# A change to a kernel

A Trainium2 kernel in raw Bass. Each change is traced through the code before it is run; then its result is given, and at the end why.

## The inputs

From the reference program:

~~~python
D_MODEL = 1024
BATCH = 1
SEQ = 256
DEPTH = 2
DEC_BATCH = 8
DEC_SEQ = 1
PAST_LEN = 1024
PAGE_SIZE = 128
N_EVEN = (DEPTH + 1) // 2
N_ODD = DEPTH // 2
H_A = 8
HD_A = 64
GDN_CONV = 4
GDN_CHUNK = 64
H_B = 8
DK_B = 64
DV_B = 64
HGRN_CHUNK = 32
H_C = 8
HD_C = 64
MOBA_BLOCK = 256
MOBA_TOPK = 3
MOBA_QBLOCK = 64
N_BUCKETS = 32
MAX_DISTANCE = 128
S5_GROUPS = 32
S5_GROUP_CH = 16
S5_STATE = 64
N_MEM = 256
MEM_H = 4
MEM_HD = 128
D_FF = 2816
FFN_CONV = 3
EPS = 1e-6
EV_IN = 4 * H_A * HD_A + 2 * H_A + H_B * (2 * DK_B + 2 * DV_B)
OD_IN = 3 * H_C * HD_C + S5_GROUPS * S5_GROUP_CH
EV_OUT = H_A * HD_A + H_B * DV_B
OD_OUT = H_C * HD_C + S5_GROUPS * S5_GROUP_CH
kernel_name = 'hybrid_gdn_hgrn2_moba_s5_decoder_step'
~~~

The reference program's inputs, by name, type and shape:

~~~text
x_prompt: float32 [1, 256, 1024]
x_sample: float32 [8, 1, 1024]
state_gdn_conv: float32 [1, 8, 3, 1536]
state_gdn: float32 [1, 8, 8, 64, 64]
state_hgrn: float32 [1, 8, 8, 64, 64]
cache_moba_k: float32 [1, 80, 128, 8, 64]
cache_moba_v: float32 [1, 80, 128, 8, 64]
state_s5_re: float32 [1, 8, 32, 64]
state_s5_im: float32 [1, 8, 32, 64]
cache_mem_k: float32 [2, 8, 256, 4, 128]
cache_mem_v: float32 [2, 8, 256, 4, 128]
state_ffn_conv: float32 [2, 8, 2, 2816]
page_table: int32 [8, 8]
mem_prompt: float32 [1, 256, 1024]
rel_bias: float32 [32, 8]
hgrn_lb_raw: float32 [3, 512]
norm_mix: float32 [2, 1024]
norm_mem: float32 [2, 1024]
norm_memkv: float32 [2, 1024]
norm_ffn: float32 [2, 1024]
mem_wq: float32 [2, 1024, 512]
mem_wkv: float32 [2, 1024, 1024]
mem_gq: float32 [2, 128]
mem_gk: float32 [2, 128]
mem_wo: float32 [2, 512, 1024]
ffn_w_gu: float32 [2, 1024, 5632]
ffn_conv_w: float32 [2, 3, 2816]
ffn_conv_b: float32 [2, 2816]
ffn_w_down: float32 [2, 2816, 1024]
ev_w_in: float32 [1, 1024, 4112]
ev_w_out: float32 [1, 1024, 1024]
gdn_conv_w: float32 [1, 4, 1536]
gdn_A_log: float32 [1, 8]
gdn_dt_bias: float32 [1, 8]
gdn_norm: float32 [1, 64]
hgrn_norm: float32 [1, 64]
od_w_in: float32 [1, 1024, 2048]
od_w_out: float32 [1, 1024, 1024]
moba_gq: float32 [1, 64]
moba_gk: float32 [1, 64]
s5_A_re: float32 [1, 32, 64]
s5_A_im: float32 [1, 32, 64]
s5_log_dt: float32 [1, 32]
s5_B_re: float32 [1, 32, 64, 16]
s5_B_im: float32 [1, 32, 64, 16]
s5_C_re: float32 [1, 32, 16, 64]
s5_C_im: float32 [1, 32, 16, 64]
s5_D: float32 [1, 32, 16]
s5_glu_w: float32 [1, 512, 1024]
~~~

## The kernel

This version passes the check below. Parts that the changes do not touch are left out, as marked.

~~~python
import math
from contextlib import ExitStack
import numpy as np
import concourse.bass as bass
from concourse import mybir
F32 = mybir.dt.float32
I32 = mybir.dt.int32
R32 = mybir.dt.float32r
ALU = mybir.AluOpType
ACT = mybir.ActivationFunctionType
AX = mybir.AxisListType.X
D = 1024
KC = D // 128
L = 256
NS = 8
T = L + NS
H = 8
HC = 4
HD = 64
CHK = 128
NCH = L // CHK
HCK = 32
MH = 4
NM = 256
DFF = 2816
FT = DFF // 128
PAGES = 8
POOL_PAGES = 80
NT = 16
# ... lines 30 to 34 left out
SLOTS = 4
SLOTW = FT * 128
# ... lines 37 to 92 left out
def make_plan():
    order, slots, slot_of = [], [], {}
    used = [0]
    def lin(name, tiles, per_slot, cols, first=0, after=None):
        for m in range(first, tiles):
            if m % per_slot == 0:
                slots.append(("w", name, m // per_slot, cols, None))
            slot_of[(name, m)] = len(slots) - 1
            order.append(("lin", name, m))
            slots[-1] = slots[-1][:4] + (("lin", name, m),)
            if after:
                after(m)
# ... lines 105 to 109 left out
        slot_of[(name, i)] = len(slots) - 1
# ... lines 111 to 145 left out
    order.append(("ss", "mix", 0))
# ... lines 147 to 153 left out
    G4 = [(t, par) for t in range(NCH) for par in range(2)]
    for g in G4:
        order.append(("KK", g))
    for g in G4:
        order.append(("X1", g))
    for l in range(1, LEV):
        for g in G4:
            order.append(("T1", l, g))
        for g in G4:
# ... lines 163 to 165 left out
    for n in ("TL", "WL"):
        for g in G4:
# ... lines 168 to 170 left out
            order.extend([("ks", 0), ("ks", 1)])
        order.extend([("u", t), ("o", t, 0), ("o", t, 1), ("S", "gdn", t)])
    lin("ev_in_b", 4, 2, 2048)
    for i in range(HC):
        order.append(("su", "gdn", i))
    lin("ev_in_b", 8, 2, 2048, 4)
# ... lines 177 to 182 stand in the diff
        order.append(("att", g))
    for k in range(L // HCK):
# ... lines 185 to 198 stand in the diff
    order.append(("bx",))
    lin("od_in", 16, 2, 2048, 8, lambda m: order.append(("hn", "moba", m - 8)))
    order.extend([("vt", 0), ("vt", 1), ("bs", 0), ("bs", 1)])
    def pages(i, part):
        if (i, part) == (2, 0):
# ... lines 204 to 226 left out
    order.extend([("s5y", 3), ("sx", "moba")])
    lin("glu", 8, 4, 2048)
    lin("od_out", 4, 2, 2048)
    order.append(("ss", "memkv", 1))
    lin("od_out", KC, 2, 2048, 4)
    memory(1)
    ffn(1)
    return order, slots, slot_of
def build(nc, A):
    order, slots, slot_of = make_plan()
# ... lines 237 to 245 left out
    slot_value, seen = [], [0] * SLOTS
    for s, (kind, _, _, _, _) in enumerate(slots):
        seen[s % SLOTS] += 16 * (4 if kind == "page" else 1)
        slot_value.append(seen[s % SLOTS])
    with ExitStack() as ctx:
# ... lines 251 to 256 left out
        def sem(name):
            return ctx.enter_context(nc.semaphore(name))
        banks = [ctx.enter_context(nc.psum_tensor(f"bank{i}", [128, 512], F32)) for i in range(NBANK)]
        def bank(key):
            return banks[no[key] % NBANK]
# ... lines 262 to 266 left out
        ring, ring_r = split_sb("ring", [128, SLOTS, SLOTW])
# ... lines 268 to 270 left out
        mix, mix_r = split_sb("mix", [128, KC, T])
        oT = sb("oT", [128, HC, T])
# ... lines 273 to 288 left out
        WORK = 22600
        work, work_r = split_sb("work", [128, WORK])
        def place(at, *dims, of=None):
            n = int(np.prod(dims))
            assert at + n <= WORK, (at, n)
            v = (work if of is None else of)[:, at:at + n]
            if len(dims) == 2:
                v = v.rearrange("p (a b) -> p a b", a=dims[0])
            if len(dims) == 3:
                v = v.rearrange("p (a b c) -> p a b c", a=dims[0], b=dims[1])
            if len(dims) == 4:
                v = v.rearrange("p (a b c d) -> p a b c d", a=dims[0], b=dims[1], c=dims[2])
            return v, at + n
# ... lines 302 to 307 left out
        ident, ones, bd = cst("ident"), cst("ones"), cst("bd")
# ... lines 309 to 317 left out
        psum_full = sem("psum_full")
        psum_free = [sem(f"psum_free{i}") for i in range(NBANK)]
        ring_full = [sem(f"ring_full{i}") for i in range(SLOTS)]
        con2_in = sem("con2_in")
        (con_in, vec_in, x_in, pages_in, hist_in, memx_in, sgs_in, shs_in, fh_in, s5_in, bias_in) = [
            sem(n) for n in ("con_in", "vec_in", "x_in", "pages_in", "hist_in", "memx_in", "sgs_in", "shs_in",
                             "fh_in", "s5_in", "bias_in")]
        act_step, dve_step, pool_step = sem("act_step"), sem("dve_step"), sem("pool_step")
        msq_ready, pages_used = sem("msq_ready"), sem("pages_used")
        sq_ready, r_ready, h_ready = sem("sq_ready"), sem("r_ready"), sem("h_ready")
        dt_ready, gate_min, gate_written = sem("dt_ready"), sem("gate_min"), sem("gate_written")
        sum_ready, x2_in, h_normed, zg_ready = [sem(n) for n in ("sum_ready", "x2_in", "h_normed", "zg_ready")]
        hsq_ready, hr_ready, hn_done = sem("hsq_ready"), sem("hr_ready"), sem("hn_done")
        mix_ready, stored, sgs_out = sem("mix_ready"), sem("stored"), sem("sgs_out")
        pads_ready, lb_step, gate_rows, conv_done, silu_done = [
            sem(n) for n in ("pads_ready", "lb_step", "gate_rows", "conv_done", "silu_done")]
# ... lines 334 to 341 stand in the diff
            sem(n) for n in ("fpads", "fconv_done", "fsilu_done", "fcopy_done")]
        wh_ready, wl_ready, xh_ready, xl_ready, ah_ready, al_ready, sq_used = [
            sem(n) for n in ("wh_ready", "wl_ready", "xh_ready", "xl_ready", "ah_ready", "al_ready", "sq_used")]
        bx_stored, qk_ready = sem("bx_stored"), sem("qk_ready")
        s5_par, s5_turned, s5_g, s5_end, s5_prod, s5_hs, s5_mats = [
            sem(n) for n in ("s5_par", "s5_turned", "s5_g", "s5_end", "s5_prod", "s5_hs", "s5_mats")]
        eps_ready, relb_ready, s5_gl2 = [sem(n) for n in ("eps_ready", "relb_ready", "s5_gl2")]
        hg_stored, mem_stored, ffn_stored, kv_stored = [
            sem(n) for n in ("hg_stored", "mem_stored", "ffn_stored", "kv_stored")]
        def full(eng, key):
            eng.wait_ge(psum_full, no[key] + 1)
        def drained(eng, key):
            eng.wait_ge(psum_free[no[key] % NBANK], no[key] // NBANK + 1)
        def drain(ins, key):
            return ins.then_inc(psum_free[no[key] % NBANK], 1)
# ... lines 357 to 363 left out
        norms = [k[1:] for k in order if k[0] == "ss"]
        xnorms = [n for n in norms if n[0] != "memkv"]
        hnorms = [n for n in norms if n[0] != "ffn"]
        square_of = lambda m: (hsq[:, 0, :], hsq[:, 1, :], tmp[:, 0, :], tmp[:, 1, :])[(m - 1) % 3 + 1 if m else 0]
        NORM_G = {"mix": "norm_mix", "memkv": "norm_memkv", "mem": "norm_mem", "ffn": "norm_ffn"}
        G4 = [(t, p) for t in range(NCH) for p in range(2)]
# ... lines 370 to 382 left out
        ws1, _ = place(e - 2048, HC, NS, HD)
        gs, _ = place(e, 5, T)
        xx, _ = place(e, 4, 256)
        ws2, e = place(e, HC, NS, HD)
# ... lines 387 to 391 left out
        zg, _ = place(WORK - HC * T, HC, T)
        mt, e2 = place(0, 4, 256)
        moff, _ = place(e2, 4, 256)
        sgs, _ = place(0, HC, NS, HD)
        flat = "p a b -> p (a b)"
        xw = sq[:, :, :].rearrange(flat)[:, 0:2048].rearrange("p (g n) -> p g n", g=4)
        t1, xt = [mix[:, :, :].rearrange(flat)[:, at:at + 1024].rearrange("p (g n) -> p g n", g=4)
                  for at in (0, 1024)]
        KB, BK, QE, VB, KE, QKD, XX = [3204 + 12 * T + n for n in (0, 4 * T, 8 * T, 12 * T, 16 * T, 16 * T + 3072,
                                                                   16 * T + 5120)]
        zq, _ = place(KB, HC, T)
        zh, _ = place(BK, HC, T)
        zi, _ = place(QE, HC, T)
        zf, _ = place(KE, HC, T)
        zk, e = place(KE + 4 * T, HC, T)
        fl, e = place(e, HC, L // HCK)
        assert e <= QKD
        lf, _ = place(VB, HC, L)
# ... lines 410 to 415 stand in the diff
        hws2, _ = place(3204, HC, NS, HD)
        hkt, e = place(e, NCH, 512)
        assert e <= KB
        SH = [place(QKD + 256 * (k % 8), HC, HD)[0] for k in range(8)]
# ... lines 420 to 427 stand in the diff
        msb, e = place(e, 2, 512)
        mpt, e = place(e, 2, 512)
        mqz, e = place(e, MH, NS, 32)
        mpm, e = place(e, 2, NM)
        mps, e = place(e, 4, 4, MH)
# ... lines 433 to 436 left out
        act_, _ = place(0, FT, T)
# ... lines 438 to 456 left out
        spt, _ = place(e - 1024, 4, 4, 4, H)
        ssc, e = place(e, 2, 1024)
        kz, _ = place(e - 1024, HC, NS, 32)
        tb5, _ = place(e - 1024, 2, NT, 32)
# ... lines 461 to 502 left out
        def _(sp):
            early = CON["neg"]
            sp.dma_start(vec[:, :], A["vec"]).then_inc(vec_in, 16)
            sp.dma_start(x[:, 0:4, :], A["x"][:, 0:4, :]).then_inc(x_in, 16)
            sp.dma_start(x[:, 4:KC, :], A["x"][:, 4:KC, :]).then_inc(x2_in, 16)
            sp.dma_start(con[:, 0:early], A["con"][:, 0:early]).then_inc(con_in, 16)
            for s, (kind, name, i, w, _) in s_slots:
                if s == SLOTS:
                    sp.dma_start(con[:, early:], A["con"][:, early:]).then_inc(con2_in, 16)
                    sp.dma_start(pages[:, :], A["pages"]).then_inc(pages_in, 16)
# ... lines 513 to 527 left out
                if kind == "w":
                    sp.dma_start(dst, A[name][i]).then_inc(ring_full[s % SLOTS], 16)
                    continue
                pool = A["pool_k"] if name == "pk" else A["pool_v"]
                for j, page in enumerate(numbers):
                    sp.dma_start(dst[:, 512 * j:512 * (j + 1)].unsqueeze(1),
                                 pool[bass.ds(page, 1)].rearrange("a p n -> p a n")).then_inc(ring_full[s % SLOTS], 16)
        @block.gpsimd
        def _(pool):
            step = Steps(pool, pool_step)
            stores = [0]
            def store(dst, src, done=None):
                pool.dma_start(dst, src).then_inc(done or stored, 16)
                if not done:
                    stores[0] += 1
# ... lines 543 to 545 left out
            pool.dma_start(ch[:, :, :], A["gconv"]).then_inc(hist_in, 16)
# ... lines 547 to 552 left out
            store(A["o_gconv"], cvo[:, :, :])
# ... lines 554 to 556 left out
            full(pool, ("ss", "mix", 0))
# ... lines 558 to 560 left out
            for gi, g in enumerate(G4):
                drained(pool, ("Z", LEV - 1, g))
                nc.gpsimd.tensor_copy(block_of(xw, gi, 1, 1), half_of(xt, gi, 1)).then_inc(xt_wide, 1)
            full(pool, ("TL", G4[3]))
            pool.dma_start(sgs, A["sgs"]).then_inc(sgs_in, 16)
            drained(pool, ("S", "gdn", NCH - 1))
            store(A["o_gdn"], sg[:, :, :])
            pool.wait_ge(sgs_in, 16)
            pool.wait_ge(w_ready, 1)
            nc.gpsimd.tensor_tensor(sgs, sgs, egc[:, :, 1:9].unsqueeze(3).broadcast_to([128, HC, NS, HD]),
                                    ALU.mult).then_inc(sdec_ready, 1)
            pool.wait_ge(sst_ready, 4)
            pool.dma_start(A["o_sgs"], sgs).then_inc(sgs_out, 16)
            pool.wait_ge(sgs_out, 16)
            full(pool, ("sO", "gdn"))
            pool.dma_start(shs, A["shs"]).then_inc(shs_in, 16)
            nc.gpsimd.memset(attb, 0.0).then_inc(att_zero, 1)
            for m in range(4, 8):
                drained(pool, ("lin", "ev_in_b", m))
            pool.wait_ge(exp_ready, 4)
            pool.wait_ge(fk_ready, HC)
            nc.gpsimd.tensor_copy(fl, qin[:, :, HCK - 1::HCK]).then_inc(hg_pool, 1)
# ... lines 583 to 589 stand in the diff
            drained(pool, ("lin", "ev_in_b", 11))
            nc.gpsimd.tensor_tensor(hws2, cst("i2", 64).unsqueeze(1).unsqueeze(1).broadcast_to([128, HC, NS, HD]),
                                    zi[:, :, L:T].unsqueeze(3).broadcast_to([128, HC, NS, HD]),
                                    ALU.mult).then_inc(w_ready, 1)
            drained(pool, ("kv", 7))
            store(A["o_hgrn"], SH[0], hg_stored)
            pool.wait_ge(sst_ready, 8)
            store(A["o_shs"], shs, hg_stored)
            def memory_io(l):
                full(pool, ("lin", "ev_in_b", 15) if l == 0 else ("sx", "moba"))
                pool.dma_start(h[:, :, 0:NM], A["memx"]).then_inc(memx_in, 16)
                pool.wait_ge(hn_done, hn_no[(f"memk{l}", MH - 1)] + 1)
                store(A["o_memk"][l], mk, mem_stored)
                drained(pool, ("lin", f"memv{l}", MH - 1))
                store(A["o_memv"][l], mv, mem_stored)
            def ffn_rows(l):
                full(pool, ("lin", f"wo{l}", KC - 1))
                nc.gpsimd.memset(gb[:, :, 0:2], 0.0).then_inc(fpads, 1)
                pool.dma_start(fh, A["fh"][l]).then_inc(fh_in, 16)
                pool.wait_ge(fh_in, 16 * (l + 1))
# ... lines 610 to 620 left out
                store(A["o_ffn"][l], fo, ffn_stored)
            memory_io(0)
            ffn_rows(0)
            full(pool, ("ss", "mix", 1))
            pool.dma_start(s5b, A["s5b"]).then_inc(s5_in, 16)
            pool.dma_start(s5c, A["s5c"]).then_inc(s5_in, 16)
            pool.wait_ge(ffn_stored, 16)
            pool.dma_start(s5bt, A["s5bt"]).then_inc(s5_in, 16)
            drained(pool, ("bx",))
            pool.dma_start(A["bias_x"], bxs).then_inc(bx_stored, 16)
            full(pool, ("lin", "od_in", 15))
            pool.dma_start(s5h, A["s5h"]).then_inc(s5_in, 16)
            pool.wait_ge(hn_done, hn_no[("moba", 7)] + 1)
            store(A["o_k"], zo[:, 4:8, :], kv_stored)
            drained(pool, ("lin", "od_in", 11))
            store(A["o_v"], zo[:, 8:12, :], kv_stored)
# ... lines 637 to 641 left out
            store(A["o_s5"], s5o[:, :, :, :])
# ... lines 643 to 649 left out
        def _(act):
# ... lines 651 to 662 left out
            def norm(i):
                kind, l = norms[i]
                w = NM if kind == "memkv" else T
                key = ("ss", kind, l)
                log_exp_tables()
                full(act, key)
                if seen["hn"]:
                    act.wait_ge(hr_ready, seen["hn"])
                seen["norm"] += 1
                f(lnb[:, 0, 0:w], bank(key)[:, 0:w], ACT.Ln, scale=1.0 / D, bias=epsc).then_inc(
                    psum_free[no[key] % NBANK], 1)
                drained(act, key)
                f(rs[:, 0:w], lnb[:, 0, 0:w], ACT.Exp, scale=-0.5).then_inc(r_ready, 1)
# ... lines 676 to 687 left out
            def hn_square(name, i, w, src):
                if i >= 2:
                    full(act, ("hn", name, i - 2))
                f(hsq[:, (hn_no[(name, 0)] + i) % 2, 0:w], src, ACT.Square).then_inc(hsq_ready, 1)
            def hn_roots(name, i, w, mean):
# ... lines 693 to 695 left out
                act.wait_ge(r_ready, seen["norm"])
# ... lines 697 to 717 left out
            def copy_out(key, dst, src):
                full(act, key)
                drain(f(dst, src, ACT.Copy), key)
            def samples_out(name, dst, nh, meanwhile=None):
                n = 2 if nh == MH else 4
                act.wait_ge(qz_ready, ["mem0", "moba", "mem1"].index(name) * 2 + 2)
# ... lines 724 to 811 left out
            def o_copy(key, p, at, t):
                full(act, key)
                drain(f(oT[64 * p:64 * p + 64, :, t * 128:(t + 1) * 128],
                        blocks(key, 4, 64 * p, 64 * p + 64), ACT.Copy), key)
            def so_copy(name):
                copy_out(("sO", name), oT[:, :, L:T], bank(("sO", name))[:, 0:32].rearrange("p (c s) -> p c s", c=HC))
# ... lines 818 to 821 left out
            def in_b(m):
                key = ("lin", "ev_in_b", m)
                b = bank(key)[:, 0:T]
                full(act, key)
                if m < 4:
                    f(zf[:, m, :], b, ACT.Sigmoid)
                    drain(f(zk[:, m, :], b, ACT.Sigmoid, scale=-1.0), key)
                elif m < 8:
                    drain(f(zq[:, m - 4, :], b, ACT.Silu), key)
                elif m < 12:
                    drain(f(zi[:, m - 8, :], b, ACT.Copy), key)
# ... lines 833 to 837 left out
            act.wait_ge(fk_ready, HC)
            f(lf, zf[:, :, 0:L], ACT.Ln).then_inc(lf_ready, 1)
            so_copy("gdn")
            for m in range(8, 12):
                in_b(m)
            act.wait_ge(dec_ready, 2)
            f(qx, d1, ACT.Exp).then_inc(exp_ready, 1)
            act.wait_ge(exp_ready, 1)
            f(kx, d1, ACT.Exp, scale=-1.0).then_inc(exp_ready, 1)
            f(qin, bcs, ACT.Exp).then_inc(exp_ready, 1)
            f(ko, d2, ACT.Exp).then_inc(exp_ready, 1)
            def out_rows(name):
                def src(i):
                    drained(act, ("sO", name))
                    return oT[:, i, :]
                return src
            headnorm("gdn", HC, T, 1.0 / HD, out_rows("gdn"), lambda i: in_b(12 + i))
            for t in range(NCH):
                copy_out(("htk", t), hkt[:, t, :], bank(("htk", t))[:, :])
                copy_out(("htv", t), hvt[:, t, :], bank(("htv", t))[:, :])
# ... lines 858 to 874 stand in the diff
                def key_rows(i):
                    drained(act, ("lin", f"memk{l}", i))
                    return mk[:, i, :]
                headnorm(f"memk{l}", MH, NM, 1.0 / 128, key_rows,
                         lambda m: copy_out(("lin", f"memv{l}", m), mv[:, m, :],
                                            bank(("lin", f"memv{l}", m))[:, 0:NM]))
# ... lines 881 to 891 left out
                def probs(i):
                    if i in (2, 4):
                        g = i // 2 - 1
                        key = ("sc", name, g)
                        act.wait_ge(mx_ready, MXN[name] + g + 1)
                        drain(f(mpm[:, g, :], bank(key)[:, 0:NM], ACT.Exp, bias=msm[:, g, 1:2], scale=128 ** -0.5,
                                accum_out=msm[:, g, 2:3]), key)
                attend(name, MH, 128, probs)
# ... lines 900 to 905 stand in the diff
            def weights_high(l, n):
                k = FFN_SLOTS * l + n
                s_ = split_slots[k]
                act.wait_ge(ring_full[s_ % SLOTS], slot_value[s_])
                if k >= 2:
                    full(act, slots[split_slots[k - 2]][4])
                w = slots[s_][3]
                f(w_hi[:, k % 2, 0:w], ring[:, s_ % SLOTS, 0:w], ACT.Copy).then_inc(wh_ready, 1)
            def ffn(l):
                n_ = norms.index(("ffn", l))
                norm(n_)
# ... lines 917 to 944 left out
            norm(norms.index(("mix", 1)))
# ... lines 946 to 1000 left out
            act.wait_ge(kv_stored, 32)
# ... lines 1002 to 1004 left out
            drained(act, ("sx", "moba"))
# ... lines 1006 to 1016 left out
        def _(pe):
            at = [0]
            def begin(key):
                assert order[at[0]] == key, (order[at[0]], key)
                if at[0] >= NBANK:
                    pe.wait_ge(psum_free[at[0] % NBANK], at[0] // NBANK)
                return bank(key)
            def end(ins):
                ins.then_inc(psum_full, 1)
                at[0] += 1
            def mm(out, lhsT, rhs, start=True, stop=True):
                return nc.tensor.matmul(out, lhsT, rhs, start=start, stop=stop, skip_group_check=True)
            def tr(out, in_):
                return nc.tensor.transpose(out, in_, ident)
            def norm(i):
                kind, l = norms[i]
                w = NM if kind == "memkv" else T
                b = begin(("ss", kind, l))
                total = {"memkv": mh[:, 0, :], "ffn": square_of(0)}.get(kind, sq[:, 0, 0:w])
                pe.wait_ge(sum_ready, i + 1)
                end(mm(b[:, 0:w], ones, total))
            def hready(i):
                n = hnorms.index(norms[i])
                return lambda k: pe.wait_ge(h_ready, KC * n + k + 1)
            def open_(key):
                assert at[0] <= no[key] < at[0] + NBANK
                if no[key] >= NBANK:
                    pe.wait_ge(psum_free[no[key] % NBANK], no[key] // NBANK)
                return bank(key)
            def close(ins, key):
                assert order[at[0]] == key
                end(ins)
            def slot(name, i):
                n = slot_of[(name, i)]
                pe.wait_ge(ring_full[n % SLOTS], slot_value[n])
                return ring[:, n % SLOTS, :]
            def slot_done(ins, name, i):
                last = slots[slot_of[(name, i)]][4]
                if last[0] == "used":
                    ins.then_inc(pages_used, 1)
                else:
                    close(ins, last)
            def lin(name, m, kc, per_slot, src, w, ready=None):
                b = begin(("lin", name, m))
                s = slot_of[(name, m)]
                if m % per_slot == 0:
                    pe.wait_ge(ring_full[s % SLOTS], slot_value[s])
                for k in range(kc):
                    if ready and m == 0:
                        ready(k)
# ... lines 1067 to 1072 stand in the diff
                n = split_no[s]
                if m % per_slot == 0:
                    pe.wait_ge(wl_ready, n + 1)
                for k in range(kc):
                    if m == 0:
                        ready(k)
                    o = ((m % per_slot) * kc + k) * 128
                    wh, wl = w_hi[:, n % 2, o:o + 128], ring_r[:, s % SLOTS, o:o + 128]
# ... lines 1081 to 1083 left out
                end(ins)
            def hn(name, i, w, lhsT):
                j = hn_no[(name, i)]
                b = begin(("hn", name, i))
                pe.wait_ge(hsq_ready, j + 1)
                end(mm(b[:, 0:w], lhsT, hsq[:, j % 2, 0:w]))
            def transposes(key, srcs):
                b = begin(key)
                for j, v in enumerate(srcs):
                    ins = tr(b[:, 128 * j:128 * (j + 1)], v)
                end(ins)
            def attend(name, n, hd, q, k, vt, between):
                pbuf, ptb = att_buf[name]
                for i in range(n + 2):
                    if i < n:
                        b = begin(("S", name, i))
# ... lines 1100 to 1103 left out
                        end(ins)
                    between(i, 0)
                    if 0 <= i - 1 < n:
                        b = begin(("PT", name, i - 1))
# ... lines 1108 to 1112 left out
                        end(ins)
# ... lines 1114 to 1123 left out
            def state_update(name, w2, n):
                pe.wait_ge(w_ready, n)
                for c in range(HC):
                    b = begin(("su", name, c))
                    end(mm(b[:, :], bd, w2[:, c, :, :].rearrange("p s v -> p (s v)")))
            def state_out(name, st, q, n):
                pe.wait_ge(sst_ready, 4 * n)
                b = begin(("sO", name))
                for c in range(HC):
                    for s in range(NS):
                        for p in range(2):
                            ps = slice(64 * p, 64 * p + 64)
                            ins = mm(b[ps, c * NS + s:c * NS + s + 1], st[ps, c, s, :], q[ps, c, L + s:L + s + 1])
                end(ins)
# ... lines 1138 to 1176 left out
            def head_products(name, v, t):
                ts = slice(t * 128, (t + 1) * 128)
                b = [open_((name, (t, p))) for p in range(2)]
                for c in range(HC):
                    for p in range(2):
                        ps = slice(64 * p, 64 * p + 64)
# ... lines 1183 to 1235 left out
            for t in range(NCH):
                ts = slice(t * 128, (t + 1) * 128)
                if t:
                    drained(pe, ("S", "gdn", t - 1))
                    b = [open_(("ks", p)) for p in range(2)]
                    for c in range(HC):
                        for p in range(2):
                            ps = slice(64 * p, 64 * p + 64)
                            ins = mm(b[p][:, c * 64:(c + 1) * 64], bk[ps, c, ts], sg[ps, c, :])
                            if c == HC - 1:
                                close(ins, ("ks", p))
                    drained(pe, ("ks", 1))
                b = begin(("u", t))
                for hh_ in range(H):
                    cs = slice(hh_ * 64, (hh_ + 1) * 64)
                    ins = mm(b[:, cs], blk(xw, 2 * t + hh_ % 2, hh_ // 2), (rhst if t else vbtok[:, 0, :])[:, cs])
                end(ins)
                drained(pe, ("u", t))
                b = [open_(("o", t, p)) for p in range(2)]
                pp = [(p, slice(64 * p, 64 * p + 64)) for p in range(2)]
                for c in range(HC):
                    cs = slice(c * 128, (c + 1) * 128)
                    if t:
                        for p, ps in pp:
                            mm(b[p][ps, cs], sg[ps, c, :], qe[ps, c, ts], True, False)
                    for p, ps in pp:
                        hh_ = 2 * c + p
                        ins = mm(b[p][ps, cs], utok[:, hh_ * 64:(hh_ + 1) * 64], blk(qkd, 2 * t + p, c), t == 0, True)
                        if c == HC - 1:
                            close(ins, ("o", t, p))
                b = begin(("S", "gdn", t))
                for hh_ in range(H):
                    ps, cs = slice(64 * (hh_ % 2), 64 * (hh_ % 2) + 64), slice(hh_ * 64, (hh_ + 1) * 64)
                    ins = mm(b[ps, (hh_ // 2) * 64:(hh_ // 2 + 1) * 64], ketok[:, t, cs], utok[:, cs])
                end(ins)
            pe.wait_ge(h_normed, 1)
            for m in range(4):
                lin("ev_in_b", m, KC, 2, h, T)
            state_update("gdn", ws2, 2)
            for m in range(4, 8):
                lin("ev_in_b", m, KC, 2, h, T)
            state_out("gdn", sgs, qkv, 1)
            for m in range(8, 16):
# ... lines 1279 to 1284 stand in the diff
                ts = slice(t * 128, (t + 1) * 128)
                transposes(("htk", t), [ko[:, c, ts] for c in range(HC)])
                drained(pe, ("lin", "ev_in_b", 11))
                transposes(("htv", t), [zi[:, c, ts] for c in range(HC)])
            for t in range(NCH):
                ts = slice(t * 128, (t + 1) * 128)
                b = [open_(("att", (t, p))) for p in range(2)]
                for c in range(HC):
                    for p in range(2):
                        ps = slice(64 * p, 64 * p + 64)
                        ins = mm(b[p][:, c * 128:(c + 1) * 128], kx[ps, c, ts], qx[ps, c, ts])
                        if c == HC - 1:
                            close(ins, ("att", (t, p)))
# ... lines 1298 to 1300 left out
            for k in range(L // HCK):
                t, r = k // 4, k % 4
                rs_ = slice(32 * r, 32 * r + 32)
                b = begin(("kv", k))
                for hh_ in range(H):
                    ps, cs = slice(64 * (hh_ % 2), 64 * (hh_ % 2) + 64), slice(hh_ * 64, (hh_ + 1) * 64)
                    ins = mm(b[ps, (hh_ // 2) * 64:(hh_ // 2 + 1) * 64], hkt[rs_, t, cs], hvt[rs_, t, cs])
                end(ins)
            for t in range(NCH):
                drained(pe, ("kv", 4 * t + 2))
                b = [open_(("ho", (t, p))) for p in range(2)]
                pp = [(p, slice(64 * p, 64 * p + 64)) for p in range(2)]
                for p in range(2):
                    drained(pe, ("att", (t, p)))
                for c in range(HC):
                    for p, ps in pp:
                        hh_ = 2 * c + p
                        mm(b[p][ps, c * 128:(c + 1) * 128], hvt[:, t, hh_ * 64:(hh_ + 1) * 64],
                           blk(attb, 2 * t + p, c), True, False)
                    for r in range(4):
                        k = 4 * t + r
                        if k:
                            for p, ps in pp:
                                ins = mm(b[p][ps, c * 128 + 32 * r:c * 128 + 32 * r + 32], SH[k][ps, c, :],
# ... lines 1325 to 1338 stand in the diff
                    lin(f"memk{l}", m, KC, 2, mh, NM, hready(i))
                norm(i + 1)
                for m in range(MH):
                    lin(f"memv{l}", m, KC, 2, mh, NM)
                    hn(f"memk{l}", m, NM, ones)
# ... lines 1344 to 1355 left out
                def keys(i, part):
                    if part or i >= 4 or i % 2 == 0:
                        return
                    b = open_(("sc", name, i // 2))
# ... lines 1360 to 1362 left out
                    for hh_ in range(MH):
                        for j in range(4):
                            o = (j % 2) * 1024 + hh_ * 256
                            ins = mm(b[32 * j:32 * j + 32, 0:NM], mqz[:, hh_, 2 * i - 2 + j, :],
                                     r[j // 2][:, o:o + NM], hh_ == 0, hh_ == MH - 1)
                            if hh_ == MH - 1 and j % 2:
                                slot_done(ins, f"ck{l}", i - 1 + j // 2)
                attend(name, MH, 128, mq, mk, mvt, keys)
                b = begin(("pt", name, 0))
# ... lines 1372 to 1375 left out
                end(ins)
# ... lines 1377 to 1398 left out
                drained(pe, ("sx", name))
# ... lines 1400 to 1517 left out
            for n in range(0, NT, 2):
                key = ("so", "moba", n // 4)
                b = open_(key) if n % 4 == 0 else bank(key)
# ... lines 1521 to 1533 left out
                if n < 4:
                    for j in (n, n + 1):
                        b5, js = begin(("s5s", j)), slice(32 * j, 32 * j + 32)
                        for c in range(HC):
                            for q in range(2):
                                o = (c * 2 + q) * NS
                                ins = mm(b5[:, o:o + NS], s5b[js, q, c, :], zo[js, 12 + c, L:T])
                        end(ins)
# ... lines 1542 to 1544 left out
            b = begin(("sx", "moba"))
# ... lines 1546 to 1548 left out
            for p in range(2):
                ps = slice(64 * p, 64 * p + 64)
                for c in range(HC):
                    for g in range(2):
                        hh_ = 2 * c + p
                        mm(b[ps, 8 * c + 4 * g:8 * c + 4 * g + 4], osm[:, g, 64 * hh_:64 * hh_ + 64],
                           sel2[:, 0, g, 4 * hh_:4 * hh_ + 4])
                ins = mm(b[ps, 32:64], ones[:, 0:64],
                         sel2[:, 1].rearrange("p g (c b j) -> p b c g j", c=HC, b=2)[:, p])
            end(ins)
            for m in range(8):
# ... lines 1560 to 1569 stand in the diff
            memory(1)
            ffn(1)
            assert at[0] == len(order)
        @block.vector
        def _(dve):
            step = Steps(dve, dve_step)
            V = nc.vector
            def tt(out, a, b, op):
                return V.tensor_tensor(out, a, b, op)
            def stt(out, a, s, b, op0, op1):
                return V.scalar_tensor_tensor(out, a, s, b, op0, op1)
            def norm(i):
                kind, l = norms[i]
                w = NM if kind == "memkv" else T
                dst = mh if kind == "memkv" else h
                src = h if kind == "memkv" else x
                dve.wait_ge(r_ready, i + 1)
                for k in range(KC):
                    stt(dst[:, k, 0:w], src[:, k, 0:w], col(NORM_G[kind], KC * l + k), rs[:, 0:w],
                        ALU.mult, ALU.mult).then_inc(h_ready, 1)
# ... lines 1590 to 1594 left out
            def sum_square(i, m):
                kind, l = norms[i]
                if m == 0:
                    return
                if kind == "memkv":
                    dve.wait_ge(msq_ready, KC * l + m + 1)
                    total, part = mh[:, 0, :], mh[:, m, :]
                else:
                    dve.wait_ge(sq_ready, KC * xnorms.index((kind, l)) + m + 1)
# ... lines 1604 to 1625 left out
            def headnorm(name, n, w, src, gain, dst, after=None):
                base = hn_no[(name, 0)]
                for i in (range(n) if isinstance(n, int) else n):
                    dve.wait_ge(hr_ready, base + i + 1)
                    stt(dst(i), src(i), gain(i), hr[:, (base + i) % 2, 0:w], ALU.mult, ALU.mult).then_inc(hn_done, 1)
# ... lines 1631 to 1633 left out
            def attend(name, n, hd, scale, after):
                pbuf, _ = att_buf[name]
# ... lines 1636 to 1679 left out
            dt0, lrd, th, k0, r_s, r_c = [par[:, i, :] for i in range(6)]
# ... lines 1681 to 1844 left out
            drain(V.tensor_copy(sg[:, :, :], bank(("S", "gdn", 0))[:, 0:256].rearrange("p (c v) -> p c v", c=HC)),
                  ("S", "gdn", 0))
# ... lines 1847 to 1859 left out
            bc4 = lambda v: v.unsqueeze(3).broadcast_to([128, HC, NS, HD])
            bc3 = lambda v: v.unsqueeze(2).broadcast_to([128, NS, HD])
            def state_update(name, w1, st, k, n):
                for c in range(HC):
                    key = ("su", name, c)
                    full(dve, key)
                    drain(tt(w1[:, c], bank(key)[:, :].rearrange("p (s v) -> p s v", s=NS), bc3(k[:, c, L:T]),
                             ALU.mult), key)
                dve.wait_ge(sdec_ready, n)
                for c in range(HC):
                    drained(dve, ("su", name, c))
                    tt(st[:, c], st[:, c], w1[:, c], ALU.add).then_inc(sst_ready, 1)
# ... lines 1872 to 1874 left out
            step(tt(ws2, cst("i2", 64).unsqueeze(1).unsqueeze(1).broadcast_to([128, HC, NS, HD]),
                    bc4(vb[:, :, L:T]), ALU.mult))
            tt(ws2, ws2, ws1, ALU.subtract).then_inc(w_ready, 1)
            def gated(gate, at):
                def after(i):
                    tt(mix[:, at + i, :], tmp[:, i % 2, :], gate[:, i, :], ALU.mult).then_inc(mix_ready, 1)
                return after
            for c in range(HC):
                drained(dve, ("lin", "ev_in_b", c))
                V.tensor_scalar(zk[:, c, :], zk[:, c, :], lbt[:, 4, c:c + 1], None, ALU.mult)
                V.tensor_scalar(zf[:, c, :], zf[:, c, :], lbt[:, 4, c:c + 1], lbt[:, 3, c:c + 1],
                                ALU.mult, ALU.add).then_inc(fk_ready, 1)
            state_update("gdn", ws1, sgs, qkv[:, 4:8, :], 1)
            dve.wait_ge(lf_ready, 1)
# ... lines 1889 to 1894 left out
            tt(ch4(d1), b4, b4[:, :, mid:mid + 1].broadcast_to([128, 32, HCK]), ALU.subtract).then_inc(dec_ready, 1)
            tt(ch4(d2), b4[:, :, end_:end_ + 1].broadcast_to([128, 32, HCK]), b4, ALU.subtract).then_inc(dec_ready, 1)
            dve.wait_ge(exp_ready, 2)
            for m in range(HC, 2 * HC):
                drained(dve, ("lin", "ev_in_b", m))
# ... lines 1900 to 1908 stand in the diff
                drain(V.copy_predicated(attb[:, gi, :].rearrange("p (n k) -> p n k", n=4),
                                        four(cst("cmask").bitcast(I32)),
                                        blocks(("att", g))), ("att", g))
            dve.wait_ge(hg_pool, 1)
            for k in range(8):
                key = ("kv", k)
                full(dve, key)
                kv = bank(key)[:, 0:256].rearrange("p (c v) -> p c v", c=HC)
                nxt = SH[(k + 1) % 8]
                if k:
                    drained(dve, ("kv", k - 1))
                    step(tt(nxt, SH[k], fl[:, :, k:k + 1].broadcast_to([128, HC, HD]), ALU.mult))
# ... lines 1921 to 1927 stand in the diff
                kv = norms.index(("memkv", l))
                for m in range(4):
                    residual(name, (m,))
                    sum_square(kv, 2 * m)
                    sum_square(kv, 2 * m + 1)
                norm(kv)
                sum_square(kv + 1, 1)
                sum_square(kv + 1, 2)
                for m in range(4, KC):
                    residual(name, (m,))
# ... lines 1938 to 1943 stand in the diff
                         lambda i: mk[:, i, :])
                headnorm(f"memq{l}", MH, T, lambda i: mq[:, i, :], lambda i: col("mem_gq", l),
                         lambda i: mq[:, i, :])
                step(V.memset(mqz, 0.0))
                for hh_ in range(MH):
# ... lines 1949 to 1952 left out
                def maxima(i):
                    if i in (2, 4):
# ... lines 1955 to 1957 left out
                        step(V.tensor_reduce(msm[:, g, 0:1], bank(key)[:, 0:NM], AX, ALU.max))
# ... lines 1959 to 1967 left out
                full(dve, ("sx", name))
                drain(V.tensor_copy(mix[:, 0:4, L:T], bank(("sx", name))[:, 0:32].rearrange("p (h s) -> p h s", h=MH)),
                      ("sx", name))
# ... lines 1971 to 1973 left out
            def weights_low(l, n):
# ... lines 1975 to 1978 left out
                tt(ring_r[:, s_ % SLOTS, 0:w], ring[:, s_ % SLOTS, 0:w], w_hi[:, k % 2, 0:w].bitcast(F32),
                   ALU.subtract).then_inc(wl_ready, 1)
            def ffn(l):
                dve.wait_ge(fpads, l + 1)
                dve.wait_ge(r_ready, norms.index(("ffn", l)) + 1)
# ... lines 1984 to 2033 left out
            dve.wait_ge(r_ready, norms.index(("mix", 1)) + 1)
# ... lines 2035 to 2084 left out
            for c in range(HC):
                for p in range(2):
                    ps = slice(64 * p, 64 * p + 64)
# ... lines 2088 to 2178 left out
            def sample_states():
                for j in range(4):
                    full(dve, ("s5s", j))
                    src = bank(("s5s", j))[:, 0:64].rearrange("p (c q s) -> p q c s", c=HC, q=2)
# ... lines 2183 to 2242 left out
            ob, pb = [b[:, 32 * i:32 * i + 32].rearrange("p (c s) -> p c s", c=HC) for i in range(2)]
            step(tt(w, vs, pb, ALU.mult))
            drain(tt(mix[:, 0:4, L:T], w, ob, ALU.add), ("sx", "moba"))
            drained(dve, ("sx", "moba"))
# ... lines 2247 to 2261 left out
            for c in range(HC):
# ... lines 2263 to 2265 left out
                drain(tt(mix[:, 4 + c, :], bank(key)[:, 0:T], tmp[:, c % 2, :], ALU.mult), key)
# ... lines 2267 to 2356 left out
def kernel(**inputs):
# ... lines 2358 to 2360 left out
    arrays, A = {}, {}
    for name, a in layout(inputs).items():
        arrays[f"in_{name}"] = a
        A[name] = nc.dram_tensor(f"in_{name}", a.shape, mybir.dt.from_np(a.dtype), kind="ExternalInput").ap()
    for name, shape in _OUT.items():
        A[name] = nc.dram_tensor(f"out_{name}", shape, F32, kind="ExternalOutput").ap()
    A["bias_x"] = nc.dram_tensor("bias_x", (8, 512), F32, kind="Internal").ap()
# ... lines 2368 to 2389 left out
~~~

## The check

Each version is built for the chip and then run in the instruction-level simulator with its race detector on. The run must end, and the outputs must be finite and agree with the reference within bounds. A version can fail by a data race, a semaphore race, a deadlock, NaN or inf, wrong values, a read of memory that it has not written, or a refusal by the build. The simulator fills memory that was never written with NaN and refuses most reads of bytes that still belong to an earlier tile.

## Change 1, to the kernel above

~~~diff
--- before.py
+++ after.py
@@ -177,6 +177,7 @@
     order.append(("sO", "gdn"))
     lin("ev_in_b", 12, 2, 2048, 8)
     lin("ev_in_b", 16, 2, 2048, 12, lambda m: order.append(("hn", "gdn", m - 12)))
+    order.append(("sO", "hgrn"))
     for t in range(NCH):
         order.extend([("htk", t), ("htv", t)])
     for g in G4:
@@ -185,14 +186,13 @@
         order.append(("kv", k))
     for g in G4:
         order.append(("ho", g))
-    for i in range(HC):
-        order.append(("su", "hgrn", i))
-    order.append(("sO", "hgrn"))
     for c in range(HC):
         order.append(("hn", "hgrn", c))
     lin("ev_out", 4, 2, 2048)
     order.append(("ss", "memkv", 0))
     lin("ev_out", KC, 2, 2048, 4)
+    for i in range(HC):
+        order.append(("su", "hgrn", i))
     memory(0)
     ffn(0)
     lin("od_in", 8, 2, 2048, after=lambda m: m or order.append(("ss", "mix", 1)))
@@ -334,8 +334,8 @@
         cvo_ready, xt_ready, xt_clear, xt_wide = [
             sem(n) for n in ("cvo_ready", "xt_ready", "xt_clear", "xt_wide")]
         w_ready, sdec_ready, sst_ready = sem("w_ready"), sem("sdec_ready"), sem("sst_ready")
-        fk_ready, lf_ready, dec_ready, exp_ready, hg_dve, hg_pool, att_zero = [
-            sem(n) for n in ("fk_ready", "lf_ready", "dec_ready", "exp_ready", "hg_dve", "hg_pool", "att_zero")]
+        fk_ready, lf_ready, dec_ready, exp_ready, hg_dve, hg_pool, att_zero, hq_ready = [
+            sem(n) for n in ("fk_ready", "lf_ready", "dec_ready", "exp_ready", "hg_dve", "hg_pool", "att_zero", "hq_ready")]
         smax_ready, p_exp, p_ready = [sem(n) for n in ("smax_ready", "p_exp", "p_ready")]
         mx_ready, pp_ready, sel_ready, qz_ready = [sem(n) for n in ("mx_ready", "pp_ready", "sel_ready", "qz_ready")]
         fpads, fconv_done, fsilu_done, fcopy_done = [
@@ -410,6 +410,8 @@
         bcs, _ = place(2048, HC, L)
         d1, e = place(XX + 2048, HC, L)
         d2, e = place(e, HC, L)
+        qfs, e = place(e, HC, NS)
+        qks, e = place(e, HC, NS)
         assert e <= WORK - HC * T, e
         qx, kx, qin, ko = lf, d1, bcs, d2
         attb, e = place(3204, 4, 512)
@@ -420,8 +422,8 @@
         hvt, _ = place(XX, NCH, 512)
         hws1, _ = place(XX, HC, NS, HD)
         shs, _ = place(0, HC, NS, HD)
-        mh, e = place(0, KC, NM)
-        mk, e = place(e, MH, NM)
+        mh, _ = place(XX + 2048, KC, NM)
+        mk, e = place(2048, MH, NM)
         mv, e = place(e, MH, NM)
         mvt, e = place(e, 2, 512)
         mq, e = place(e, MH, T)
@@ -583,7 +585,7 @@
             pool.wait_ge(hg_pool, 1)
             nc.gpsimd.tensor_tensor(ko, ko, zk[:, :, 0:L], ALU.mult).then_inc(hg_pool, 1)
             nc.gpsimd.tensor_tensor(qin, qin, zq[:, :, 0:L], ALU.mult).then_inc(hg_pool, 1)
-            pool.wait_ge(shs_in, 16)
+            full(pool, ("sO", "hgrn"))
             nc.gpsimd.tensor_tensor(shs, shs, zf[:, :, L:T].unsqueeze(3).broadcast_to([128, HC, NS, HD]),
                                     ALU.mult).then_inc(sdec_ready, 1)
             full(pool, ("ho", G4[3]))
@@ -858,17 +860,17 @@
             act.wait_ge(mix_ready, HC)
             for t, p in G4:
                 o_copy(("ho", (t, p)), p, 0, t)
-            so_copy("hgrn")
             headnorm("hgrn", HC, T, 1.0 / HD, out_rows("hgrn"))
             def memory_norm(l):
                 act.wait_ge(memx_in, 16 * (l + 1))
-                act.wait_ge(hg_stored if l == 0 else kv_stored, 32)
                 for m in range(KC):
                     f(mh[:, m, :], h[:, m, 0:NM], ACT.Square).then_inc(msq_ready, 1)
                 norm(norms.index(("memkv", l)))
             memory_norm(0)
             squares("ev_out")
             def memory(l):
+                if l:
+                    act.wait_ge(kv_stored, 32)
                 for m in range(MH):
                     copy_out(("lin", f"memk{l}", m), mk[:, m, :], bank(("lin", f"memk{l}", m))[:, 0:NM])
                 norm(norms.index(("mem", l)))
@@ -900,6 +902,8 @@
                 copy_out(("pt", name, 0), mps, bank(("pt", name, 0))[:, :].rearrange(
                     "p (n j h) -> p n j h", n=4, j=4)[:, :, :, 0:MH])
                 samples_out(name, mos, MH)
+                if l == 0:
+                    act.wait_ge(hg_stored, 32)
                 weights_high(l, 0)
                 weights_high(l, 1)
                 split_x(f"wo{l}", l, range(KC))
@@ -1067,6 +1071,17 @@
                     o = ((m % per_slot) * kc + k) * 128
                     ins = mm(b[:, 0:w], ring[:, s % SLOTS, o:o + 128], src[:, k, 0:w], k == 0, k == kc - 1)
                 end(ins)
+            def half_product(name, m, k0, src, ready=None):
+                b = open_(("lin", name, m)) if k0 == 0 else bank(("lin", name, m))
+                s = slot_of[(name, m)]
+                pe.wait_ge(ring_full[s % SLOTS], slot_value[s])
+                for k in range(k0, k0 + 4):
+                    if ready and m == 0:
+                        ready(k)
+                    o = ((m % 2) * KC + k) * 128
+                    ins = mm(b[:, 0:T], ring[:, s % SLOTS, o:o + 128], src[:, k, 0:T], k == 0, k == KC - 1)
+                if k0:
+                    close(ins, ("lin", name, m))
             def lin3(name, m, kc, per_slot, hi, lo, ready):
                 b = begin(("lin", name, m))
                 s = slot_of[(name, m)]
@@ -1279,6 +1294,15 @@
                 lin("ev_in_b", m, KC, 2, h, T)
                 if m >= 12:
                     hn("gdn", m - 12, T, bd)
+            pe.wait_ge(hq_ready, 1)
+            pe.wait_ge(shs_in, 16)
+            b = begin(("sO", "hgrn"))
+            for c in range(HC):
+                for s in range(NS):
+                    for p in range(2):
+                        ps = slice(64 * p, 64 * p + 64)
+                        mm(b[ps, c * NS + s:c * NS + s + 1], shs[ps, c, s, :], qfs[ps, c, s:s + 1])
+            end(mm(b[:, 32:64], bd, qks.rearrange("p c s -> p (c s)")))
             pe.wait_ge(hg_dve, 2)
             pe.wait_ge(hg_pool, 3)
             for t in range(NCH):
@@ -1325,14 +1349,19 @@
                                          qin[ps, c, 32 * k:32 * k + 32], False, r == 3)
                                 if (c, r) == (HC - 1, 3):
                                     close(ins, ("ho", (t, p)))
-            state_update("hgrn", hws2, 3)
-            state_out("hgrn", shs, zq, 2)
+            pe.wait_ge(mix_ready, 4)
+            half_product("ev_out", 0, 0, mix)
             for c in range(HC):
                 hn("hgrn", c, T, bd)
-            for m in range(KC):
-                if m == 4:
-                    norm(norms.index(("memkv", 0)))
-                lin("ev_out", m, KC, 2, mix, T, lambda k: pe.wait_ge(mix_ready, k + 1))
+                if c % 2:
+                    half_product("ev_out", 1 + c // 2, 0, mix)
+            half_product("ev_out", 3, 0, mix)
+            for m in range(4):
+                half_product("ev_out", m, 4, mix, lambda k: pe.wait_ge(mix_ready, k + 1))
+            norm(norms.index(("memkv", 0)))
+            for m in range(4, KC):
+                lin("ev_out", m, KC, 2, mix, T)
+            state_update("hgrn", hws2, 3)
             def memory(l):
                 i = norms.index(("memkv", l))
                 for m in range(MH):
@@ -1560,10 +1589,14 @@
                 lin("glu", m, HC, 4, ygl, T, lambda k: pe.wait_ge(s5_gl2, k + 1))
             for j in range(H):
                 drained(pe, ("O", "moba", j))
+            drained(pe, ("sx", "moba"))
+            for m in range(2):
+                half_product("od_out", m, 0, mix)
             for c in range(HC):
                 drained(pe, ("lin", "glu", 2 * c))
-            drained(pe, ("sx", "moba"))
-            for m in range(KC):
+            for m in range(2):
+                half_product("od_out", m, 4, mix)
+            for m in range(2, KC):
                 if m == 4:
                     norm(norms.index(("memkv", 1)))
                 lin("od_out", m, KC, 2, mix, T)
@@ -1900,9 +1933,17 @@
             tt(qx, qx, zq[:, :, 0:L], ALU.mult).then_inc(hg_dve, 1)
             dve.wait_ge(fk_ready, HC)
             tt(kx, kx, zk[:, :, 0:L], ALU.mult).then_inc(hg_dve, 1)
+            tt(qfs, zq[:, :, L:T], zf[:, :, L:T], ALU.mult)
+            tt(qks, zq[:, :, L:T], zk[:, :, L:T], ALU.mult).then_inc(hq_ready, 1)
             dve.wait_ge(zg_ready, 4)
             headnorm("gdn", HC, T, lambda i: oT[:, i, :], lambda i: col("gdn_norm"), lambda i: tmp[:, i % 2, :],
                      gated(zg, 0))
+            drained(dve, ("lin", "ev_in_b", 11))
+            full(dve, ("sO", "hgrn"))
+            b = bank(("sO", "hgrn"))
+            ob, pb = [b[:, 32 * i:32 * i + 32].rearrange("p (c s) -> p c s", c=HC) for i in range(2)]
+            step(tt(qks, zi[:, :, L:T], pb, ALU.mult))
+            drain(tt(oT[:, :, L:T], qks, ob, ALU.add), ("sO", "hgrn"))
             dve.wait_ge(att_zero, 1)
             for gi, g in enumerate(G4):
                 full(dve, ("att", g))
@@ -1921,7 +1962,6 @@
                     drain(tt(nxt, nxt, kv, ALU.add), key)
                 else:
                     drain(V.tensor_copy(nxt, kv), key)
-            state_update("hgrn", hws1, shs, zk, 2)
             headnorm("hgrn", HC, T, lambda i: oT[:, i, :], lambda i: col("hgrn_norm"), lambda i: tmp[:, i % 2, :],
                      gated(zh, 4))
             def residual_summed(name, l):
@@ -1938,6 +1978,7 @@
                     sum_square(kv + 1, m - 1)
                 sum_square(kv + 1, KC - 1)
             residual_summed("ev_out", 0)
+            state_update("hgrn", hws1, shs, zk, 2)
             def memory(l):
                 norm(norms.index(("mem", l)))
                 headnorm(f"memk{l}", MH, NM, lambda i: mk[:, i, :], lambda i: col("mem_gk", l),
~~~

### Trace

1. The diff, in order.
   - Plan: `("sO","hgrn")` moves to after `ev_in_b` 15. The four `("su","hgrn",i)` move to after all of `ev_out`, before `memory(0)`.
   - New semaphore `hq_ready`.
   - New tiles `qfs` and `qks` after `d2`.
   - `mh` moves from 0 to `XX + 2048`; `mk` stays at 2048.
   - Pool: the `shs_in` wait before the `shs` decay becomes `full(pool, ("sO","hgrn"))`.
   - ACT: `so_copy("hgrn")` goes. The `hg_stored`/`kv_stored` wait leaves `memory_norm`; `kv_stored` goes to `memory(1)`, `hg_stored` to before `weights_high(0, 0)`.
   - PE: `half_product` is added, with an early hgrn `sO`, split `ev_out`, a later `state_update("hgrn")` and a split for `od_out` 0 and 1.
   - DVE: `qfs`/`qks` products, the `sO` sum into `oT[:, :, L:T]`, and `state_update("hgrn")` moved after `residual_summed("ev_out", 0)`.

2. Space, with T = 264. `KB` = 3204 + 3168 = 6372, `KE` = 6372 + 4224 = 10596, `QKD` = 13668, `XX` = 15716. `d1` is 17764..18788 and `d2` 18788..19812. `qfs` is 19812..19844 and `qks` 19844..19876. The limit in the assert is 22600 − 1056 = 21544, so it holds. `mh` is 17764 + 2048 = 19812, so it covers `d1` and `d2` and stops just short of `qfs`.

3. Does the new `mh` overwrite live data in layer 0? `d1` is `kx`, read by the `att` matmuls; `d2` is `ko`, read by the `htk` transposes. ACT writes `mh` in `memory_norm(0)` only after its `o_copy` calls waited for `ho`, and `psum_full` counts in order, so both readers are complete. `hws1` is 15716..17764 and ends where `mh` begins. For layer 1 the tenants of 17764..19812 are on lines left out.

4. The early `sO`. `qfs = zq*zf` and `qks = zq*zk` on the last 8 columns are written by DVE after the drains of `ev_in_b` 4 to 7 and after `fk_ready` 4; `zf` and `zk` were finished by DVE itself before `fk_ready`. The last of the two carries `hq_ready`, and PE waits for it, then for `shs_in` 16. Columns 0..31 take `shs·(q f)`, columns 32..63 take `bd` times `qks`, a head sum. DVE then forms `zi * pb + ob`. This equals q·(f S + k v), the old result. Does the pool alter `shs` too early? `full(pool, ("sO","hgrn"))` holds it until PE has read. The removed `shs_in` wait is covered, since PE waited for it before that key completes.

5. `oT[:, :, L:T]`: DVE writes it after `headnorm("gdn")`, whose `hr_ready` waits imply that the gdn squares were taken. ACT's `out_rows("hgrn")` waits `drained(act, ("sO","hgrn"))` before reading. DVE rewrites `qks` after `full` of `sO`, so PE's read is finished. That closes too.

6. `half_product` order. At `half_product("ev_out", 0, 0)` the next order key is `hn hgrn 0`, and `ev_out` 0 is four keys ahead. `ev_out` 1 opens after two `hn`, three ahead. `ev_out` 2 and 3 open after four `hn`, two and three ahead. With eight banks, the count the Trainium skill gives for PSUM, these pass the assert `at[0] <= no[key] < at[0] + NBANK` if `NBANK` is 8; its line is left out. The second halves close 0, 1, 2, 3 in plan order, then `ss memkv 0` follows. `mix_ready` 4 covers chunks 0..3 and `ready(k)` for k = 4..7 covers the rest. Each tile has its own bank, so the `start` of one does not clear another's bits.

7. The moved state update and its consumers. Who increments `sst_ready`? DVE's `tt(st[:, c], st[:, c], w1[:, c], ALU.add).then_inc(sst_ready, 1)`: four from gdn, four from hgrn. Value 8 therefore exists only after DVE has run `state_update("hgrn", hws1, shs, zk, 2)`, which now stands after `residual_summed("ev_out", 0)`. Who waits for 8? The pool, in unchanged lines: `pool.wait_ge(sst_ready, 8)`, then `store(A["o_shs"], shs, hg_stored)`, and only then, in program order, `memory_io(0)`.

8. What is behind that pool wait? `memory_io(0)` issues `pool.dma_start(h[:, :, 0:NM], A["memx"]).then_inc(memx_in, 16)`. It is the only printed increment of `memx_in`, and 16 per layer matches `act.wait_ge(memx_in, 16 * (l + 1))`. So the load of `memx` cannot be issued until `sst_ready` is 8.

9. Does anything before DVE's state update need `memx`? Inside `residual_summed("ev_out", 0)`:
   - m = 0: `residual`, then `sum_square(kv, 0)` returns at once, then `sum_square(kv, 1)` runs `dve.wait_ge(msq_ready, KC * l + m + 1)`, value 2.
   - `msq_ready` comes from ACT's `f(mh[:, m, :], h[:, m, 0:NM], ACT.Square).then_inc(msq_ready, 1)`.
   - ACT stands before it at `act.wait_ge(memx_in, 16)`.
   
   So DVE needs `msq_ready` 2, ACT needs `memx_in` 16, the pool needs `sst_ready` 8, and that needs DVE past this point.

10. Could another path open the cycle? The PE side repeats it: `norm(norms.index(("memkv", 0)))` waits for `sum_ready` from the same DVE sums, and `state_update("hgrn", hws2, 3)` comes after it, so the `su` banks are not filled either. Pool work is in one program order, and a semaphore wait on the issuing sequencer precedes the DMA it guards; the Trainium skill says DMA engines themselves do not wait on semaphores, the issuing sequencer does. In the version before, DVE ran the state update before `residual_summed`, so `sst_ready` 8 came without `memx`. The cycle is new.

11. Remaining places. The `hg_stored` wait before `weights_high(0, 0)` guards `act_` (0..5808) over `shs`, but is never reached. `hws2` at 3204..5252 overlaps `mv` (3072..4096); ACT writes `mv` only after `full` of `memv`, later than `su` in order. In the `od_out` split, the drains of `O` and `sx` precede chunks 0..3 and the `glu` drains precede 4..7, so that closes.

12. Weighing: the values and orderings of the early `sO`, the halves and the moved tiles hold as far as printed. The cycle of pool, ACT and DVE over `sst_ready` 8, `memx_in` 16 and `msq_ready` 2 lies on every schedule and is met in the first layer, before the layer 1 uses of `mh` whose neighbours are not printed. The run is expected to stop with these engines waiting on each other.

Verdict before the run: it deadlocks (chance of passing: 3 in 100).

### Result

The version failed with a data race.

~~~text
RaceCondition: Single-core race (core 0)
READ(oT) without proper synchronization with prior op WRITE(oT) which is Activation instruction #143, but this READ is only synchronized with Activation instructions through #142.
Prior Instruction I-2781 : ACT Activation wait:S[psum_full]>=160 out=[dt.float32@oT_set:[[1056, 64], [264, 4], [1, 128]]] in=[dt.float32@bank7_set:[[512, 64], [1, 512]], 0, 1, 0] func=ActivationFunctionType.Copy  update:S[psum_free7]++1
Current Instruction I-2789 : ACT Activation wait:S[psum_free6]>=18 out=[dt.float32@hsq_set:[[528, 128], [1, 264]]] in=[dt.float32@oT_set:[[1056, 128], [1, 264]], 0, 1, 0] func=ActivationFunctionType.Square  update:S[hsq_ready]++1
~~~

## Trying a fix

The ACT `Square` that reads `oT` waits only for `psum_free6` 18, the drain of `("sO", "hgrn")`. The earlier ACT copy into `oT` waited for `psum_full` 160: it is the `o_copy` of `("ho", G4[3])`, and it updates `psum_free7`. Before the change, `so_copy("hgrn")` followed those copies on ACT, so its drain also proved them complete. DVE now gives that drain before the `att` work, so it proves nothing about them. Deleting `so_copy("hgrn")` set this off. ACT needs the drain of the last `ho`. Step 5 checked only the sample columns. The cycle of steps 7 to 10 also remains: the pool must issue `memx` before waiting for `sst_ready` 8. Loading early keeps the later state update; `h` is free once `ev_in_b` 15 is full.

~~~diff
--- before.py
+++ after.py
@@ -594,4 +594,6 @@
                                     zi[:, :, L:T].unsqueeze(3).broadcast_to([128, HC, NS, HD]),
                                     ALU.mult).then_inc(w_ready, 1)
+            full(pool, ("lin", "ev_in_b", 15))
+            pool.dma_start(h[:, :, 0:NM], A["memx"]).then_inc(memx_in, 16)
             drained(pool, ("kv", 7))
             store(A["o_hgrn"], SH[0], hg_stored)
@@ -599,6 +601,7 @@
             store(A["o_shs"], shs, hg_stored)
             def memory_io(l):
-                full(pool, ("lin", "ev_in_b", 15) if l == 0 else ("sx", "moba"))
-                pool.dma_start(h[:, :, 0:NM], A["memx"]).then_inc(memx_in, 16)
+                if l:
+                    full(pool, ("sx", "moba"))
+                    pool.dma_start(h[:, :, 0:NM], A["memx"]).then_inc(memx_in, 16)
                 pool.wait_ge(hn_done, hn_no[(f"memk{l}", MH - 1)] + 1)
                 store(A["o_memk"][l], mk, mem_stored)
@@ -861,4 +864,5 @@
             for t, p in G4:
                 o_copy(("ho", (t, p)), p, 0, t)
+            drained(act, ("ho", G4[3]))
             headnorm("hgrn", HC, T, 1.0 / HD, out_rows("hgrn"))
             def memory_norm(l):
~~~

The last `ho` drain comes from the very copy the message names, and covers the earlier ACT copies too. The `memx` load no longer depends on `sst_ready` 8, so ACT can supply `msq_ready` and DVE can reach the state update; each layer still adds 16 to `memx_in`. No tile grows. The main risk is layer 1, where `mh` now lies at 17764..19812 beside tenants on left-out lines, with its `kv_stored` wait moved later. A pass is more likely than not. Chance of passing: 70 in 100.

The patched version passed the check.

The run confirms both mends together, not each alone; the patched version was not run on a chip. The patch cures the race and keeps the whole change. "it is the `o_copy` of `("ho", G4[3])`" is false: the plan puts `sO` at key 142 and `ho` at 159 to 162, so it is that of `G4[0]`. "the very copy the message names" is false too: the awaited drain is the last copy's.

## Why change 1 failed

The rule that decides the case is the race detector's: a place in ACT's order is not completion, so the Square needs a wait or an explicit drain that also covers ACT's own earlier writes to `oT`. Before the change, `so_copy` stood behind the four copies in ACT's FIFO and gave the increment that `out_rows` waits for, so one wait fenced all of them. The drain of the last `ho` copy gives the same cover: it is an ACT increment behind the other three copies.

Whether the race alone would do harm on a chip is unclear (not run); the cycle of steps 7 to 10 would hang the unpatched version there all the same. The Trainium skill measured stale same-engine reads on DVE and for a ScalarE accumulator used as a scale, and says back-to-back ACTIVATEs overlap. The last copy, directly before the Square, looks more exposed than the first one.

The trace in hindsight. Step 5's "That closes too." is false. Its wait is in the code, but the step checked only columns `L:T`, though the Square reads the whole row, 264 columns, including those the four `o_copy` calls write. Step 1 noted "`so_copy("hgrn")` goes" but no step listed what its drain had ordered. The printed `o_copy` gives the drain of `ho`, and nothing printed on ACT waited for such a drain before the Square.

Step 12 is false where it says that the orderings of the early `sO` hold, and in the stop it expects: ACT reaches `headnorm("hgrn", ...)` before `memory_norm(0)`, so the race comes before the cycle. The cycle of steps 7 to 10 follows from the printed code, but no run reached it. The patched version lacks it, since the pool issues the layer 0 `memx` load ahead of `pool.wait_ge(sst_ready, 8)`.

Step 3 left the layer 1 tenants of the new `mh` open, and the passing run reported no fault there. Step 6 left NBANK open; the bank numbers in the message fit 8.

To carry over. When a copy is deleted or its drain moves to another engine, list every earlier write on the old engine that its semaphore also fenced, and check that every reader of those writes, one on the same engine included, still has a wait that covers them.
